# A change to a kernel

A Trainium2 kernel in Tile. Each change is traced through the code before it is run; then its result is given, and at the end why.

## The inputs

From the reference program:

~~~python
D_MODEL = 1024
BATCH = 1
SEQ = 1024
DEPTH = 1
DEC_BATCH = 8
DEC_SEQ = 8
PAST_LEN = 512
PAGE_SIZE = 128
N_BRANCH = 4
MIX_W = D_MODEL // 4
SB_HEADS = 4
SB_HD = MIX_W // SB_HEADS
SB_BLOCK = 128
SB_BIAS_INIT = -7.0
CONV_W = 3
RW_HD = 64
RW_HEADS = MIX_W // RW_HD
RW_DECAY_LORA = 32
RW_A_LORA = 32
RW_G_LORA = 64
RW_COLS = 3 * MIX_W + RW_DECAY_LORA + RW_A_LORA + RW_G_LORA
RW_GN_EPS = 64e-5
CHUNK = 128
SGU_GROUPS = 4
SGU_GD = MIX_W // SGU_GROUPS
N_MEM = 256
X_HEADS = 4
X_HD = D_MODEL // X_HEADS
D_FF = 4 * D_MODEL
ALPHA = (2 * DEPTH) ** 0.25
BETA = (8 * DEPTH) ** -0.25
LN_EPS = 1e-5
OFF_B = 3 * MIX_W
OFF_C = 6 * MIX_W
OFF_D = OFF_C + RW_COLS
IN_COLS = OFF_D + 2 * MIX_W
kernel_name = 'stickbreak_conv_rwkv7_sgu_hybrid_step'
~~~

The reference program's inputs, by name, type and shape:

~~~text
x_prompt: float32 [1, 1024, 1024]
x_sample: float32 [8, 8, 1024]
mem_prompt: float32 [1, 256, 1024]
cache_k: float32 [1, 40, 128, 4, 64]
cache_v: float32 [1, 40, 128, 4, 64]
page_table: int32 [8, 4]
cache_mem_k: float32 [1, 8, 256, 4, 256]
cache_mem_v: float32 [1, 8, 256, 4, 256]
state_conv: float32 [1, 8, 2, 256]
state_wkv: float32 [1, 8, 4, 64, 64]
state_shift: float32 [1, 8, 896]
w_in: float32 [1, 1024, 2944]
sb_bias: float32 [1, 4]
w_gate: float32 [1, 1024, 4096]
b_gate: float32 [1, 4096]
w_branch: float32 [1, 4, 256, 1024]
w_o: float32 [1, 1024, 1024]
conv_w: float32 [1, 3, 256]
rw_mu: float32 [1, 896]
rw_w0: float32 [1, 256]
rw_w2: float32 [1, 32, 256]
rw_a0: float32 [1, 256]
rw_a2: float32 [1, 32, 256]
rw_g2: float32 [1, 64, 256]
rw_kk: float32 [1, 256]
rw_ka: float32 [1, 256]
rw_rk: float32 [1, 4, 64]
rw_gn_g: float32 [1, 256]
rw_gn_b: float32 [1, 256]
sgu_ln_g: float32 [1, 256]
sgu_ln_b: float32 [1, 256]
sgu_ws: float32 [1, 4, 128, 128]
sgu_b: float32 [1, 4, 128]
w_mq: float32 [1, 1024, 1024]
w_mk: float32 [1, 1024, 1024]
w_mv: float32 [1, 1024, 1024]
w_mo: float32 [1, 1024, 1024]
w_up: float32 [1, 1024, 4096]
w_down: float32 [1, 4096, 1024]
ln1_g: float32 [1, 1024]
ln1_b: float32 [1, 1024]
ln2_g: float32 [1, 1024]
ln2_b: float32 [1, 1024]
ln3_g: float32 [1, 1024]
ln3_b: float32 [1, 1024]
~~~

## The kernel

This version passes the check below. Parts that the changes do not touch are left out, as marked.

~~~python
from contextlib import ExitStack
import numpy as np
import concourse.bass as bass
import concourse.tile as tile
from concourse import mybir
F32 = mybir.dt.float32
F32R = mybir.dt.float32r
I32 = mybir.dt.int32
AF = mybir.ActivationFunctionType
ALU = mybir.AluOpType
AX = mybir.AxisListType
PSUM = bass.MemoryType.PSUM
DRAM = bass.MemoryType.DRAM
T = 1088
NP = 1024
CH = ((0, 384), (384, 384), (768, 320))
DEC = float(np.exp(-0.5))
ALPHA = float(2.0 ** 0.25)
C_BG, C_CONV, C_MU, C_W0, C_A0, C_KK, C_KA, C_RK, C_GNG, C_GNB, C_SB = 0, 32, 38, 45, 47, 49, 51, 53, 55, 57, 59
NVEC = 63
CTEMPS = 7
HR = (slice(0, 64), slice(64, 128))
def sv(a, x):
    return a.rearrange("p (s x) -> p s x", x=x)
class Kern:
    def __init__(self, ctx, tc, I, O, dbg=None):
        self.ctx, self.tc, self.nc, self.I, self.O, self.dbg = ctx, tc, tc.nc, I, O, dbg
        self.wk2 = False
    def pool(self, name, bufs=1, **kw):
        if kw.get("space") is not DRAM:
            kw["reuse_waits"] = "tile"
        return self.tc.tile_pool(name=name, bufs=bufs, **kw)
    def g(self, name, shape=None, pool=None, dtype=F32):
        return (pool or self.gp).tile(shape or [128, 1152], dtype, name=name, tag="g")
# ... lines 35 to 37 left out
    def wk_ps(self, name="wk", tag="wk"):
        return self.psw.tile([128, 512], F32, name=name, tag=tag, bufs=2 if tag == "wk" and self.wk2 else None)
    def act_tables(self, after):
        ld = self.nc.scalar.preload_act_table_set("natural_log_exp_and_others")
        self.tc.add_manual_dep(ld.ins, after.ins.name, mybir.DependencyInfo(mybir.DependencyClass.NoSync, mybir.DependencyReason.DATA),
                               reason="the functions before it are in another set")
        return ld
    def split_w(self, src, eng=None, pool=None):
        nc = self.nc
        ph, pl = pool or (self.whi, self.wlo)
        raw = self.wraw.tile([128, 1024], F32, name="wraw", tag="raw")
# ... lines 49 to 54 left out
    def gemm_b(self, ps, n, w, x, kts=8, first=True, last=True):
# ... lines 56 to 62 left out
    def gemm_a(self, ps, n, t, act, w, kts=8):
# ... lines 64 to 84 left out
    def run(self):
        tc, nc, I, O = self.tc, self.nc, self.I, self.O
        ctx = self.ctx
        const = ctx.enter_context(self.pool("const"))
        self.dr = ctx.enter_context(self.pool("scratch", space=DRAM))
        self.wraw = ctx.enter_context(self.pool("wraw", 2))
# ... lines 91 to 94 left out
        self.sm = s_w.enter_context(self.pool("small", 2))
        self.lo_eng = nc.gpsimd
        ident = self.ident = const.tile([128, 128], F32, name="ident")
        vec = self.vec = const.tile([128, NVEC], F32, name="vec")
        eps = self.eps = const.tile([128, 4], F32, name="eps")
# ... lines 100 to 104 left out
        nc.sync.dma_start(vec, I["vec"])
        nc.sync.dma_start(ident, I["ident"])
        nc.vector.memset(eps[:, 0:1], 1e-5)
        nc.vector.memset(eps[:, 1:2], 64e-5)
        nc.vector.memset(eps[:, 2:3], 1.0)
        self.hC = self.dr.tile([128, 7, 1097], F32, name="hC")
        self.hD = self.dr.tile([128, 9, 512], F32, name="hD")
# ... lines 112 to 117 stand in the diff
        self.db = s_db.enter_context(self.pool("db", 3))
        s_c = ExitStack()
        self.tp = s_c.enter_context(self.pool("ctemps", 1, side="right"))
        cc = s_c.enter_context(self.pool("cC", side="right"))
        self.psw = s_c.enter_context(self.pool("psc", 1, space=PSUM))
        self.psa = s_c.enter_context(self.pool("psa", 1, space=PSUM))
        self.wk2 = True
        self.h_c(cc)
# ... lines 126 to 146 stand in the diff
        self.pw = s_pw.enter_context(self.pool("pw", 3))
        self.psw = s_m.enter_context(self.pool("psg", 3, space=PSUM))
        self.lo_eng = nc.vector
        mix = self.gates()
        s_x.close()
        s_pw.close()
        s_act = ExitStack()
# ... lines 154 to 158 left out
        self.psw = ctx.enter_context(self.pool("psw2", 4, space=PSUM))
# ... lines 160 to 162 left out
        nc, I = self.nc, self.I
# ... lines 164 to 171 left out
    def h_tile(self, src, chunks=(0, 1, 2), w=None):
# ... lines 173 to 179 left out
    def h_a(self):
        nc, I, O = self.nc, self.I, self.O
# ... lines 182 to 193 left out
        st = [self.g("stv", [128, 9, 128], self.db) for _ in range(2)]
# ... lines 195 to 205 left out
        for pr in range(2):
            nc.gpsimd.dma_start(self.vA[pr], st[pr].rearrange("p a b -> p (a b)"))
            nc.gpsimd.dma_start(O["v"][pr], st[pr].rearrange("p a b -> p (a b)"))
    def sb_chunk(self, ps, w, bias, carry, mask):
        nc = self.nc
        z, e, s = (self.ab.tile([128, 512], F32, name=x, tag=x) for x in ("z", "e", "s"))
        nc.scalar.activation(z[:, :w], ps, AF.Identity, bias=bias)
        nc.vector.tensor_scalar(e[:, :w], z[:, :w], 40.0, None, op0=ALU.min)
        nc.scalar.activation(e[:, :w], e[:, :w], AF.Exp)
        nc.scalar.activation(e[:, :w], e[:, :w], AF.Ln, bias=self.eps[:, 2:3])
        nc.vector.tensor_max(e[:, :w], z[:, :w], e[:, :w])
        if mask:
            mo, mw, m, neg = mask
            nc.vector.tensor_mul(e[:, mo:mo + mw], e[:, mo:mo + mw], m)
        rev = e[:, :w][:, ::-1]
        nc.vector.tensor_tensor_scan(s[:, :w][:, ::-1], rev, rev, carry if carry is not None else 0.0, op0=ALU.add, op1=ALU.max)
        nc.gpsimd.tensor_sub(z[:, :w], z[:, :w], s[:, :w])
        if mask:
# ... lines 224 to 334 stand in the diff
            col = lambda j: self.vec[:, C_CONV + 2 * j + pr:C_CONV + 2 * j + pr + 1]
            zp = self.g("zp", pool=db)
            smp = zp[:, 1026:1106].rearrange("p (s x) -> p s x", x=10)
            nc.vector.memset(zp[:, 0:2], 0.0)
            stc = self.sm.tile([128, 16], F32, name="stc", tag="stc")
# ... lines 340 to 366 left out
    def h_d(self):
        nc, I = self.nc, self.I
        for half in range(2):
            w = [self.split_w(I["w_d"][half * 2 + j]) for j in range(2)]
            wd = lambda kt: tuple(a[:, (kt % 4) * 256:(kt % 4) * 256 + 256] for a in w[kt // 4])
            for t0 in (0, 4, 8):
                st = self.g("stD", [128, 4, 256], self.db)
                nt = min(4, 9 - t0)
                for t in range(t0, t0 + nt):
                    ps = self.mm_ps()
                    self.gemm_a(ps, 256, t, self.xact, wd)
                    d = st[:, t - t0, :]
                    if t < 8:
                        nc.scalar.copy(d, ps[:, :256])
                    else:
                        nc.scalar.copy(d[0:64], ps[64:128, :256])
                        nc.vector.tensor_add(d[0:64], d[0:64], ps[0:64, :256])
# ... lines 384 to 390 stand in the diff
        nc.sync.dma_start(sb, I["sgu_b"])
        ws = dp.tile([128, 4, 128], F32, name="ws")
        nc.sync.dma_start(ws.rearrange("p a b -> p (a b)"), I["sgu_ws"])
        w8 = dp.tile([64, 4, 64], F32, name="ws8")
        nc.sync.dma_start(w8.rearrange("p a b -> p (a b)"), I["sgu_ws8"])
        tm = dp.tile([128, 192], F32, name="tmask")
# ... lines 397 to 438 stand in the diff
        for i in range(ng):
            nc.vector.bn_stats(st[:P, i, :], d[:, i * 512:min(n, i * 512 + 512)])
# ... lines 441 to 448 stand in the diff
    def ct(self, name, tag="t"):
        return self.tp.tile([128, 2, 264], F32, name=name, tag=tag, bufs=CTEMPS if tag == "t" else 4)
    def cf(self, name, n, tag="t"):
        return self.ct(name, tag).rearrange("p r n -> p (r n)")[:, :2 * n].rearrange("p (r n) -> p r n", n=n)
    def h_c(self, cc):
        nc, I, O = self.nc, self.I, self.O
# ... lines 455 to 457 left out
        st, w = {}, {}
# ... lines 459 to 462 left out
        def part(m, chunks):
            smp = sv(st[m][:, 1025:1097], 9)
# ... lines 465 to 473 left out
        order = (6, 2, 3, 0, 1, 4, 5)
# ... lines 475 to 489 left out
    def branch_c(self, cc):
        nc, I, O = self.nc, self.I, self.O
        vec = self.vec
        self.cc = cc
# ... lines 494 to 498 left out
        for t, x in ((cm, "cmask"), (self.lw, "lora"), (self.smask, "smask"), (self.te, "teye")):
            nc.sync.dma_start(t, I[x])
        nc.vector.tensor_scalar(self.omu, vec[:, C_MU:C_MU + 7], -1.0, 1.0, op0=ALU.mult, op1=ALU.add)
# ... lines 502 to 525 stand in the diff
        n, x, o, w = (64, 8, 1025, 72) if smp else (256, 64, 256 * c, 257)
        ns = n // x
        V = lambda q, pr: vec[:, q + pr:q + pr + 1]
        flat = lambda a: a.rearrange("p r n -> p (r n)")
        by = lambda a: a.rearrange("p r (s x) -> p (r s) x", x=x)
        d = {"c": c, "n": n, "x": x, "ns": ns}
# ... lines 532 to 552 left out
        sg, a = self.cf("sg", n), self.cf("aa", n)
        for rows, dst, b in ((slice(0, 32), sg, C_W0), (slice(32, 64), a, C_A0)):
            ps = self.wk_ps("lo")
            for pr in range(2):
                nc.tensor.matmul(ps[:, pr * 256:pr * 256 + n], self.lw[rows, 128 * pr:128 * pr + 128], tl[rows, :n], start=True, stop=True)
            for pr in range(2):
                last = nc.scalar.activation(dst[:, pr], ps[:, pr * 256:pr * 256 + n], AF.Sigmoid, bias=V(b, pr))
        self.act_tables(last)
# ... lines 561 to 569 stand in the diff
            nc.scalar.mul(kk[:, pr], k[:, pr], V(C_KK, pr))
        nc.scalar.activation(rn, kk, AF.Square)
        ps = headsum(rn)
        nc.vector.tensor_scalar(rn, ps, 1e-24, None, op0=ALU.max)
        nc.scalar.activation(rn, rn, AF.Ln)
        nc.scalar.activation(rn, rn, AF.Exp, scale=-0.5)
        nc.vector.tensor_mul(kk, kk, rn)
        at, bh, kh, v = (self.cf(q, n, "v") for q in ("at", "bh", "kh", "v"))
        rt = flat(cc.tile([128, 2, 256], F32, name="rt", tag="rt", bufs=2))[:, :2 * n].rearrange("p (r n) -> p r n", n=n)
        nc.vector.scalar_tensor_tensor(by(at), by(kk), -1.0, Pp[:, :, 0:x], op0=ALU.mult, op1=ALU.mult)
        nc.gpsimd.tensor_mul(bh, kk, a)
        nc.vector.tensor_mul(bh, bh, Pi)
        for pr in range(2):
            nc.vector.tensor_scalar(a[:, pr], a[:, pr], 1.0, V(C_KA, pr), op0=ALU.subtract, op1=ALU.mult)
        nc.vector.scalar_tensor_tensor(k, a, 1.0, k, op0=ALU.add, op1=ALU.mult)
# ... lines 585 to 592 stand in the diff
        nc.sync.dma_start(raw[:, :, :w], self.hC[:, 4:6, o:o + w])
        for i in range(2):
            mu, om = vec[:, C_MU + 4 + i:C_MU + 5 + i], self.omu[:, 4 + i:5 + i]
            if smp:
                cur, prev, out = sv(raw[:, i, 0:72], 9)[:, :, 1:9], sv(raw[:, i, 0:72], 9)[:, :, 0:8], sv(v[:, i], 8)
# ... lines 598 to 601 left out
        ps = headsum(r)
# ... lines 603 to 605 left out
        d.update(at=at, bh=bh, kh=kh, v=v, rt=rt)
        return d
    def c_blocks(self, d):
        nc, cm, cc = self.nc, self.cm, self.cc
        smp = d["c"] == 4
        nblk, nb = (1, 64) if smp else (2, 128)
        at, bh, kh, rt, v = (d[q] for q in ("at", "bh", "kh", "rt", "v"))
        tok = d["tok"] = cc.tile([128, 4, 4, 128], F32, name="tok", tag="tok", bufs=2)
        Mrb = d["Mrb"] = cc.tile([128, 4, 2, 128], F32, name="Mrb", tag="Mrb", bufs=2)
        U = d["U"] = cc.tile([128, 2, 2, 2, 64], F32, name="U", tag="U", bufs=2)
        Y = d["Y"] = cc.tile([128, 2, 256], F32, name="Y", tag="Y", bufs=2)
# ... lines 617 to 621 left out
        for pr in range(2):
# ... lines 623 to 645 left out
    def c_solve(self, d):
        nc, cc, c = self.nc, self.cc, d["c"]
        L = d["L"]
        Ld = self.dr.tile([4, 8, 32, 32], F32, name="Ld", tag=f"Ld{c}")
        Li = cc.tile([128, 32, 32], F32, name="Li", tag="Li")
        Ti = cc.tile([128, 8, 32], F32, name="Ti", tag="Ti")
        tp = cc.tile([128, 8, 32], F32, name="tpr", tag="tpr")
        for q in range(4):
            nc.sync.dma_start(Ld[q].rearrange("i s t -> s i t"), L[32 * q:32 * q + 32, :, :, 32 * q:32 * q + 32].rearrange("s b h t -> s (b h) t"))
        for e in range(4):
            nc.sync.dma_start(Li[32 * e:32 * e + 32], Ld.rearrange("q i s t -> (q i) s t"))
        if c < 4:
            Lf = L.rearrange("p b h t -> p (b h) t")
            nc.gpsimd.tensor_mul(Lf, Lf, self.cm[:, None, 384:512].to_broadcast([128, 8, 128]))
        nc.gpsimd.tensor_copy(Ti, self.te)
        nc.gpsimd.memset(Li.rearrange("p a b -> p (a b)")[:, 0::33], 1.0)
        tf = tp.rearrange("p a s -> p (a s)")
        for t in range(1, 32):
            h = t // 4 + 1
            tv = tf[:, :h * (t + 1)].rearrange("p (a s) -> p a s", s=t + 1)
            nc.vector.tensor_mul(tv, Ti[:, 0:h, 0:t + 1], Li[:, 0:t + 1, t:t + 1].rearrange("p s o -> p o s").to_broadcast([128, h, t + 1]))
            nc.vector.tensor_reduce(Ti[:, 0:h, t:t + 1], tv, axis=AX.X, op=ALU.add)
        Td = self.dr.tile([4, 8, 8, 4, 32], F32, name="Td", tag=f"Td{c}")
        for e in range(4):
            nc.sync.dma_start(Td[:, :, :, e, :].rearrange("q i l t -> (q i) l t"), Ti[32 * e:32 * e + 32])
        TT = d["TT"] = cc.tile([128, 8, 128], F32, name="TT", tag="TT")
        nc.gpsimd.memset(TT, 0.0)
        for q in range(4):
            nc.sync.dma_start(TT[32 * q:32 * q + 32, :, 32 * q:32 * q + 32], Td[q].rearrange("i l e t -> (l e) i t"))
    def c_uw(self, d):
        nc, cc = self.nc, self.cc
        smp = d["c"] == 4
        nblk, nb = (1, 64) if smp else (2, 128)
        TT, U, L = d["TT"], d["U"], d["L"]
        WT = d["WT"] = cc.tile([128, 2, 256], F32, name="WT", tag="WT")
# ... lines 681 to 696 left out
        for pr, b, pb, atok in work:
# ... lines 698 to 701 left out
            for hh in range(2):
                nc.tensor.matmul(ps[HR[hh], 128:128 + nb], atok[:, HR[hh]], TT[:nb, 2 * pb + hh, :nb], start=True, stop=True)
            nc.scalar.copy(U[:nb, b, :, pr, :], ps[:nb, 0:128].rearrange("p (h i) -> p h i", h=2))
            nc.scalar.copy(WT[:, pr, cs], ps[:, 128:128 + nb])
    def c_chain(self, d, S):
        nc, cc = self.nc, self.cc
        pairs = [(pr, hh) for pr in range(2) for hh in range(2)]
# ... lines 709 to 714 stand in the diff
            st = self.psa.tile([128, 2, 512], F32, name="st", tag="st")
            yps, sn = st[:, 0, 128:256], st[:, 1, 128:256]
            for pr, hh in pairs:
                nc.tensor.matmul(st[q, hh, cols(pr)], WT[HR[hh], pr, ts], S[HR[hh], pr, :], start=True, stop=True)
            nc.vector.tensor_add(two(SA)[q], st[q, :, 0:128], two(U[:, b])[q])
            tmp = cc.tile([128, 2, 64], F32, name="tmpS", tag="tmpS", bufs=2)
# ... lines 721 to 727 left out
            S2 = cc.tile([128, 2, 64], F32, name="S", tag="S", bufs=2)
# ... lines 729 to 733 left out
            S = S2
        return S
    def c_sample(self, d):
        nc, I, O, cm, cc = self.nc, self.I, self.O, self.cm, self.cc
        tok, Mrb, U, WT, rt, Y, pc = (d[q] for q in ("tok", "Mrb", "U", "WT", "rt", "Y", "pc"))
        for pr in range(2):
# ... lines 740 to 766 left out
    def c_norm(self, d):
        nc, vec, cc, n = self.nc, self.vec, self.cc, d["n"]
        V = lambda q, pr: vec[:, q + pr:q + pr + 1]
        c0 = NP if d["c"] == 4 else 256 * d["c"]
        Y = d["Y"][:, :, :n]
        q, bo = (cc.tile([128, 2, 256], F32, name=x, tag=x)[:, :, :n] for x in ("gnq", "bor"))
        nc.sync.dma_start(bo, self.bonus[:, :, c0:c0 + n])
        ps = self.wk_ps("gn")
        pv = ps[:, :2 * n].rearrange("p (r n) -> p r n", n=n)
        nc.tensor.matmul(pv, self.bones, Y, start=True, stop=True)
        nc.vector.scalar_tensor_tensor(Y, pv, -1.0 / 64, Y, op0=ALU.mult, op1=ALU.add)
        nc.scalar.activation(q, Y, AF.Square)
        ps = self.wk_ps("gn")
        pv = ps[:, :2 * n].rearrange("p (r n) -> p r n", n=n)
        nc.tensor.matmul(pv, self.bones, q, start=True, stop=True)
        nc.scalar.activation(q, pv, AF.Ln, bias=self.eps[:, 1:2], scale=1.0 / 64)
        nc.scalar.activation(q, q, AF.Exp, scale=-0.5)
        nc.vector.tensor_mul(Y, Y, q)
        for pr in range(2):
            nc.scalar.activation(Y[:, pr], Y[:, pr], AF.Identity, scale=V(C_GNG, pr), bias=V(C_GNB, pr))
        nc.gpsimd.tensor_add(Y, Y, bo)
        ps = self.wk_ps("gt")
        for pr in range(2):
# ... lines 790 to 796 stand in the diff
            raw = self.wraw.tile([128, 1024], F32, name="mraw", tag="raw")
            nc.sync.dma_start(raw, I["memT"][j])
            h = mp.tile([128, 4, 256], F32R, name=f"memh{j}")
            l = mp.tile([128, 4, 256], F32R, name=f"meml{j}")
            rv = raw.rearrange("p (k n) -> p k n", n=256)
            nc.scalar.copy(h, rv)
            nc.vector.tensor_sub(l, rv, h.bitcast(F32))
            mh.append(h)
            ml.append(l)
        x = lambda kt: (mh[kt // 4][:, kt % 4, :], ml[kt // 4][:, kt % 4, :])
        for m in range(8):
# ... lines 808 to 815 stand in the diff
                ps = self.mm_ps()
                tk = slice(t * 128, t * 128 + 128)
                steps = []
                for kt in range(8):
                    wh, wl = (a[:, (kt % 4) * 256:(kt % 4) * 256 + 256] for a in w[kt // 4])
                    xh, xl = x(kt)
# ... lines 822 to 829 stand in the diff
        order = (3, 1, 2, 0)
        def load(i):
            bh = [self.g("bhi", pool=mp, dtype=F32R) for _ in range(2)]
            bl = [self.g("blo", pool=mp, dtype=F32R) for _ in range(2)]
            for c, (c0, n) in enumerate(CH):
# ... lines 835 to 841 left out
        nxt = load(order[0])
        for gi, i in enumerate(order):
            bh, bl, pw = nxt
            for m in range(8):
                ms = slice(m * 128, m * 128 + 128)
                hi, lo = self.split_w(I["w_gate"][8 * i + m])
                if m == 4 and gi < 3:
                    nxt = load(order[gi + 1])
                for c, (c0, n) in enumerate(CH):
# ... lines 851 to 857 left out
                    sg = mp.tile([128, 384], F32, name="sg", tag="sg", bufs=3)
# ... lines 859 to 866 left out
        return self.split_w(src, pool=(self.pw, self.pw))
# ... lines 868 to 884 left out
        gb = [self.g("lng", [128, 1024]), self.g("lnb", [128, 1024])]
# ... lines 886 to 926 left out
    def softmax(self, ps, name="pT"):
        nc, sm = self.nc, self.sm
        v = ps.rearrange("p (h k) -> p h k", k=256)
        mx = sm.tile([128, 2], F32, name="mx", tag="mx")
        nc.vector.tensor_reduce(mx, v, axis=AX.X, op=ALU.max)
# ... lines 932 to 946 left out
    def rest(self, act):
        nc, I, O, ctx = self.nc, self.I, self.O, self.ctx
        self.whi = ctx.enter_context(self.pool("whi2", 4))
        self.wlo = ctx.enter_context(self.pool("wlo2", 4))
        self.sm = ctx.enter_context(self.pool("small2", 2))
        self.gp = ctx.enter_context(self.pool("g3", 11))
        rows = lambda d: (lambda t: d[t * 128:min(T, t * 128 + 128)])
# ... lines 954 to 961 stand in the diff
            nc.gpsimd.dma_start(self.x1d[t][:P], y[t][:P])
        x1 = self.to_act(y)
        q = [self.g("q") for _ in range(8)]
        at = self.new_act()
        sT = self.wk_ps("ssT")
# ... lines 967 to 976 left out
        def sample_weights():
            st = self.sm.tile([128, 512], F32, name="sT", tag="p")
# ... lines 979 to 1068 left out
        gb = [self.g("lng", [128, 1024]), self.g("lnb", [128, 1024])]
        for i in range(2):
            nc.sync.dma_start(gb[i], I["ln"][4 + i])
        for t in range(9):
            P = 128 if t < 8 else 64
# ... lines 1074 to 1078 left out
def _consts():
# ... lines 1080 to 1089 left out
    cm[:64, 512:576] = (c8 & (s < t))[:64, :64]
    cm[:64, 576:640] = (c8 & (s <= t))[:64, :64]
    cm[:64, 640:648] = np.arange(64)[:, None] // 8 == np.arange(8)[None]
# ... lines 1093 to 1105 stand in the diff
    sm = np.concatenate([np.arange(512) % 64 != 0, np.arange(128) % 8 != 0]).astype(f)
    return {"cmask": cm, "amask": am, "tmask": tm, "smask": np.tile(sm, (128, 1)), "teye": te.reshape(128, 8, 32), "ident": np.eye(128, dtype=f)}
def _prep(a):
    x = np.concatenate([a["x_prompt"][0], a["x_sample"].reshape(64, 1024)])
    xT = x.T.reshape(8, 128, T).transpose(1, 0, 2)
# ... lines 1111 to 1125 left out
    d["w_mv"] = quarter(a["w_mv"][0])
    d["w_up"] = _ktiles(a["w_up"][0], 128).reshape(32, 128, 1024)
    d["w_down"] = a["w_down"][0].reshape(32, 128, 1024)
# ... lines 1129 to 1136 stand in the diff
    cols = lambda v: v.reshape(-1, 128).T
    rep = lambda v: np.tile(v.reshape(1, -1), (128, 1))
    d["vec"] = np.concatenate([cols(a["b_gate"][0]), cols(a["conv_w"][0]), cols(a["rw_mu"][0]), cols(a["rw_w0"][0]),
                               cols(a["rw_a0"][0]), cols(a["rw_kk"][0]), cols(a["rw_ka"][0]), cols(a["rw_rk"][0]),
                               cols(a["rw_gn_g"][0]), cols(a["rw_gn_b"][0]), rep(a["sb_bias"][0])], 1)
    d["ln"] = np.stack([rep(a[k][0]) for k in ("ln1_g", "ln1_b", "ln2_g", "ln2_b", "ln3_g", "ln3_b")])
    d["sgu_ln"] = np.concatenate([rep(a["sgu_ln_g"][0]), rep(a["sgu_ln_b"][0])], 1)
    ws = a["sgu_ws"][0]
    d["sgu_ws"] = ws.transpose(2, 0, 1).reshape(128, 512)
    w8 = np.zeros((8, 8, 4, 8, 8), ws.dtype)
# ... lines 1147 to 1150 left out
    sb = np.zeros((128, 8), b.dtype)
    sb[:, 0:4] = b
    sb[:64, 4:8] = np.tile(b[:8], (8, 1))
# ... lines 1154 to 1161 left out
def _post(o):
    kT = o["kT"].reshape(256, T).T
    v = o["v"].reshape(2, 128, 9, 128).transpose(2, 1, 0, 3).reshape(1152, 256)
    mk = o["mkT"].transpose(1, 0, 2).reshape(1024, 256).T
    mv = o["mv"].transpose(1, 0, 2).reshape(256, 1024)
# ... lines 1167 to 1178 left out
    return tuple(np.ascontiguousarray(x) for x in out)
# ... lines 1180 to 1193 left out
~~~

## The check

Each version is built for the chip and then run in the instruction-level simulator with its race detector on. The run must end, and the outputs must be finite and agree with the reference within bounds. A version can fail by a data race, a semaphore race, a deadlock, NaN or inf, wrong values, a read of memory that it has not written, or a refusal by the build. The simulator fills memory that was never written with NaN and refuses most reads of bytes that still belong to an earlier tile. Tile gives a tile its slot at its first write; tiles of one tag take their slots in the order in which the code first writes them, while other ready work may be reordered; a deadlock over slots is found when the kernel is built. The race detector takes semaphore waits and drains, with what follows from them, as order. Queue order serves between TensorE's matmuls and transposes, except in the row-tile case below; on another engine it does not order a compute instruction's write after an earlier compute instruction's read, whatever the distance. It also counts as data races, when nothing orders them, two engines on one PSUM bank and 32-partition quadrant, reads included; two matmuls from different row tiles of one tiling mode into one bank and quadrant; and two Pool instructions in which different Q7 cores both read or both write the same 16 partitions, the cores being counted from each operand's start partition. A wait on an engine's compute instruction covers its earlier compute instructions. Most reads of SBUF or PSUM bytes last written under another tensor's name are refused, padding included.

## Change 1, to the kernel above

~~~diff
--- before.py
+++ after.py
@@ -112,6 +112,7 @@
         self.qk = self.dr.tile([4, 128, T], F32, name="qk")
         self.vA = self.dr.tile([2, 128, 1152], F32, name="vA")
         self.br = [self.dr.tile([2, 128, T], F32, name=f"br{i}") for i in range(4)]
+        self.mkv = self.dr.tile([2, 128, 2048], F32, name="mkv")
         self.bonus = self.dr.tile([128, 2, T], F32, name="bonus")
         self.x1d = self.dr.tile([9, 128, 1024], F32, name="x1d")
         s_db = ExitStack()
@@ -126,21 +127,21 @@
         self.branch_c(cc)
         self.wk2 = False
         s_c.close()
+        self.h_d()
         self.h_a()
-        self.h_d()
-        s_d = ExitStack()
-        self.psw = s_d.enter_context(self.pool("psdd", 2, space=PSUM))
-        self.branch_d(s_d.enter_context(self.pool("dD", side="right")))
-        s_d.close()
+        self.branch_b()
+        s_db.close()
         s_a = ExitStack()
         self.gp = s_a.enter_context(self.pool("gA", 6, side="right"))
-        self.ab = s_a.enter_context(self.pool("aslots", 4, side="right"))
+        self.ab = s_a.enter_context(self.pool("aslots", 3, side="right"))
         ca = s_a.enter_context(self.pool("cA", side="right"))
         self.psw = s_a.enter_context(self.pool("psA", 1, space=PSUM))
-        self.branch_a(ca)
+        with self.pool("dD", side="right") as dp:
+            self.branch_d(dp)
+            self.branch_a(ca)
+        with self.pool("memx") as mp:
+            self.mem_kv(mp)
         s_a.close()
-        self.branch_b()
-        s_db.close()
         s_m = ExitStack()
         self.mp = s_m.enter_context(self.pool("mixp", 16))
         s_pw = ExitStack()
@@ -224,111 +225,112 @@
             nc.gpsimd.tensor_add(z[:, mo:mo + mw], z[:, mo:mo + mw], neg)
         nc.scalar.activation(z[:, :w], z[:, :w], AF.Exp)
         return z, s
-    def transpose_sb(self, src, n):
+    def transpose_sb(self, blocks):
         nc = self.nc
         dst = self.ab.tile([128, 4, 128], F32, name="wT", tag="wT")
-        nb = (n + 127) // 128
-        rows = min(n, 128)
+        nb, rows = len(blocks), blocks[0].shape[-1]
         ps = self.psw.tile([128, 512], F32, name="wtp", tag="wtp", bufs=2)
-        for j in range(nb):
-            nc.tensor.transpose(ps[:rows, j * 128:j * 128 + 128], src[:, j * 128:j * 128 + rows], self.ident)
+        for j, b in enumerate(blocks):
+            nc.tensor.transpose(ps[:rows, j * 128:j * 128 + 128], b, self.ident)
         nc.vector.tensor_copy(dst[:rows, :nb, :], ps[:rows, :nb * 128].rearrange("p (j q) -> p j q", q=128))
         return dst
     def branch_a(self, ca):
         nc, I = self.nc, self.I
-        am = ca.tile([128, 385], F32, name="am")
+        am = ca.tile([128, 387], F32, name="am")
         nc.sync.dma_start(am, I["amask"])
-        pt = ca.tile([128, 32], I32, name="pt")
+        pt = ca.tile([128, 40], I32, name="pt")
         nc.sync.dma_start(pt, I["page_table"])
-        ptf = ca.tile([128, 32], F32, name="ptf")
+        ptf = ca.tile([128, 40], F32, name="ptf")
         nc.vector.tensor_copy(ptf, pt)
-        nc.vector.tensor_scalar(ptf, ptf, 128.0, am[:, 384:385], op0=ALU.mult, op1=ALU.add)
-        rows = ca.tile([128, 32], I32, name="rows")
+        nc.vector.tensor_scalar(ptf[:, 0:32], ptf[:, 0:32], 128.0, am[:, 384:385], op0=ALU.mult, op1=ALU.add)
+        nc.vector.tensor_scalar(ptf[:, 32:40], ptf[:, 32:40], 32.0, am[:, 385:386], op0=ALU.mult, op1=ALU.add)
+        rows = ca.tile([128, 40], I32, name="rows")
         nc.vector.tensor_copy(rows, ptf)
-        own = []
+        pairs, own = [], []
         for pr in range(2):
             qT, kT, v = self.g("qT"), self.g("kT"), self.g("v", [128, 9, 128])
             nc.sync.dma_start(qT[:, :T], self.qk[pr])
             nc.sync.dma_start(kT[:, :T], self.qk[2 + pr])
             nc.sync.dma_start(v.rearrange("p a b -> p (a b)"), self.vA[pr])
             nc.gpsimd.tensor_scalar(qT[:, :T], qT[:, :T], 0.125, None, op0=ALU.mult)
-            nc.scalar.preload_act_table_set("natural_log_exp_and_others")
-            for i in range(8):
-                n = (i + 1) * 128
-                yps = self.wk_ps("yps", "y")
-                carry = [None, None]
-                for o in range(i // 4 * 512, -1, -512):
-                    w = min(512, n - o)
-                    zps = [self.psw.tile([128, 512], F32, name="z", tag="z", bufs=3) for _ in range(2)]
-                    for hh in range(2):
-                        R = slice(64 * hh, 64 * hh + 64)
-                        nc.tensor.matmul(zps[hh][:, :w], qT[R, i * 128:i * 128 + 128], kT[R, o:o + w], start=True, stop=True)
-                    for hh in range(2):
-                        R = slice(64 * hh, 64 * hh + 64)
-                        wt, S = self.sb_chunk(zps[hh][:, :w], w, self.vec[:, C_SB + 2 * pr + hh:C_SB + 2 * pr + hh + 1], carry[hh],
-                                              (i * 128 - o, 128, am[:, 0:128], am[:, 128:256]) if carry[hh] is None else None)
-                        carry[hh] = S[:, 0:1]
-                        wT = self.transpose_sb(wt, w)
-                        for j in range(w // 128):
-                            nc.tensor.matmul(yps[R, 0:128], v[:, o // 128 + j, R], wT[:, j, :], start=o == i // 4 * 512 and j == 0,
-                                             stop=o == 0 and j == w // 128 - 1)
-                yo = self.ab.tile([128, 128], F32, name="yo", tag="yo")
-                nc.scalar.copy(yo, yps[:, 0:128])
-                nc.gpsimd.dma_start(self.br[0][pr][:, i * 128:i * 128 + 128], yo)
-            qx = ca.tile([128, 1152], F32, name=f"qx{pr}")
-            nc.gpsimd.memset(qx, 0.0)
-            qo = ca.tile([128, 128], F32, name=f"qo{pr}")
-            nc.gpsimd.memset(qo, 0.0)
+            pairs.append((qT, kT, v))
+            qb = ca.tile([128, 8, 2, 8], F32, name=f"qb{pr}")
+            nc.gpsimd.memset(qb, 0.0)
             for hh in range(2):
-                R = slice(64 * hh, 64 * hh + 64)
-                nc.vector.tensor_copy(qx[R, 64 * hh:64 * hh + 1088].rearrange("p (s x) -> p s x", x=136)[:, :, 0:8],
-                                      qT[R, NP:T].rearrange("p (s q) -> p s q", q=8))
-                nc.vector.tensor_copy(qo[R, 64 * hh:64 * hh + 64], qT[R, NP:T])
+                nc.vector.tensor_copy(qb[HR[hh], :, hh, :], sv(qT[HR[hh], NP:T], 8))
             kv = ca.tile([128, 192], F32, name=f"kv{pr}")
             nc.vector.tensor_copy(kv[:, 0:64], kT[:, NP:T])
             nc.vector.tensor_copy(kv[0:64, 64:192], v[0:64, 8, :])
-            own.append((qx, qo, kv))
-        self.sample_a(own, am, rows)
-    def sample_a(self, own, am, rows):
+            own.append((qb.rearrange("p s h q -> p (s h q)"), kv))
+        self.sample_a(own, am, rows, ca)
+        for pr in range(2):
+            qT, kT, v = pairs[pr]
+            for i4 in range(2):
+                yo = self.ab.tile([128, 4, 128], F32, name="yo", tag="yo", bufs=1)
+                for i in range(4 * i4, 4 * i4 + 4):
+                    n = (i + 1) * 128
+                    yps = self.wk_ps("yps", "y")
+                    carry = [None, None]
+                    for o in range(i // 4 * 512, -1, -512):
+                        w = min(512, n - o)
+                        zps = [self.psw.tile([128, 512], F32, name="z", tag="z", bufs=2) for _ in range(2)]
+                        for hh in range(2):
+                            nc.tensor.matmul(zps[hh][:, :w], qT[HR[hh], i * 128:i * 128 + 128], kT[HR[hh], o:o + w], start=True, stop=True)
+                        for hh in range(2):
+                            wt, S = self.sb_chunk(zps[hh][:, :w], w, self.vec[:, C_SB + 2 * pr + hh:C_SB + 2 * pr + hh + 1], carry[hh],
+                                                  (i * 128 - o, 128, am[:, 0:128], am[:, 128:256]) if carry[hh] is None else None)
+                            first, carry[hh] = carry[hh] is None, S[:, 0:1]
+                            wT = self.transpose_sb([wt[:, j * 128:j * 128 + 128] for j in range(w // 128)])
+                            for j in range(w // 128):
+                                nc.tensor.matmul(yps[:, HR[hh]], wT[:, j, :], v[:, o // 128 + j, HR[hh]], start=first and hh == 0 and j == 0,
+                                                 stop=o == 0 and j == w // 128 - 1)
+                    nc.vector.tensor_copy(yo[:, i % 4, :], yps[:, 0:128])
+                yT = self.transpose_sb([yo[:, j, :] for j in range(4)])
+                nc.gpsimd.dma_start(self.br[0][pr, :, i4 * 512:i4 * 512 + 512], yT.rearrange("p j q -> p (j q)"))
+    def sample_a(self, own, am, rows, ca):
         nc, I = self.nc, self.I
-        zp = [self.psw.tile([128, 512], F32, name="zp", tag="z", bufs=3) for _ in range(2)]
+        gather = lambda t, src, j: nc.gpsimd.indirect_dma_start(t, None, src, bass.IndirectOffsetOnAxis(ap=rows[:, j:j + 1], axis=0))
+        zT = [self.psw.tile([128, 4, 128], F32, name="zT", tag="z", bufs=2) for _ in range(2)]
         for s in range(8):
             for j in range(4):
-                kp = self.ab.tile([128, 256], F32, name="kp", tag="pg", bufs=4)
-                nc.gpsimd.indirect_dma_start(kp, None, I["kpages"], bass.IndirectOffsetOnAxis(ap=rows[:, 4 * s + j:4 * s + j + 1], axis=0))
+                kp = self.ab.tile([128, 256], F32, name="kp", tag="kp", bufs=4)
+                gather(kp, I["kpages"], 4 * s + j)
                 for pr in range(2):
-                    nc.tensor.matmul(zp[pr][:, 128 * j:128 * j + 128], own[pr][0][:, 128 * s:128 * s + 128], kp[:, 128 * pr:128 * pr + 128],
-                                     start=s == 0 and j == 0, stop=s == 7 and j == 3)
+                    nc.tensor.matmul(zT[pr][:, j, 16 * s:16 * s + 16], kp[:, 128 * pr:128 * pr + 128], own[pr][0][:, 16 * s:16 * s + 16],
+                                     start=True, stop=True)
         wTs, yps = [], []
         for pr in range(2):
-            qx, qo, kv = own[pr]
-            zo = self.psw.tile([128, 512], F32, name="zo", tag="z", bufs=3)
-            nc.tensor.matmul(zo[:, 0:64], qo, kv[:, 0:64], start=True, stop=True)
-            bias = self.sm.tile([128, 1], F32, name="sbb", tag="sbb")
-            for hh in range(2):
-                R = slice(64 * hh, 64 * hh + 64)
-                nc.vector.tensor_copy(bias[R], self.vec[R, C_SB + 2 * pr + hh:C_SB + 2 * pr + hh + 1])
+            qb, kv = own[pr]
+            zs = self.ab.tile([128, 4, 128], F32, name="zs", tag="zs", bufs=1)
+            nc.vector.tensor_copy(zs, zT[pr])
+            zp = self.psw.tile([128, 512], F32, name="zp", tag="wtp", bufs=2)
+            for j in range(4):
+                nc.tensor.transpose(zp[:, 128 * j:128 * j + 128], zs[:, j, :], self.ident)
+            zo = self.wk_ps("zo", "y")
+            nc.tensor.matmul(zo[:, 0:64], qb, kv[:, 0:64], start=True, stop=True)
+            bias = ca.tile([128, 1], F32, name=f"sbb{pr}")
+            sb = self.vec[:, C_SB + 2 * pr:C_SB + 2 * pr + 2]
+            nc.vector.tensor_sub(bias, sb[:, 1:2], sb[:, 0:1])
+            nc.vector.scalar_tensor_tensor(bias, bias, am[:, 386:387], sb[:, 0:1], op0=ALU.mult, op1=ALU.add)
             wo, S = self.sb_chunk(zo[:, 0:64], 64, bias, None, (0, 64, am[:, 256:320], am[:, 320:384]))
-            wp, _ = self.sb_chunk(zp[pr][:, :], 512, bias, S[:, 0:1], None)
-            wT, wTo = self.transpose_sb(wp, 512), self.transpose_sb(wo, 64)
+            wp, _ = self.sb_chunk(zp, 512, bias, S[:, 0:1], None)
+            wT, wTo = self.transpose_sb([wp[:, u::4] for u in range(4)]), self.transpose_sb([wo[:, 0:64]])
             wTs.append(wT)
-            y = self.psw.tile([128, 512], F32, name="yps", tag="z", bufs=3)
+            y = self.wk_ps("yps", "y") if pr == 0 else self.psw.tile([128, 512], F32, name="ysp", tag="d", bufs=1)
             nc.tensor.matmul(y[:, 0:128], kv[0:64, 64:192], wTo[0:64, 0, :], start=True, stop=False)
             yps.append(y)
-        cols = lambda a, s: a.rearrange("p (h x) -> p h x", x=64)[:, :, 8 * s:8 * s + 8]
         for s in range(8):
-            for j in range(4):
-                vp = self.ab.tile([128, 256], F32, name="vp", tag="pg", bufs=4)
-                nc.gpsimd.indirect_dma_start(vp, None, I["vpages"], bass.IndirectOffsetOnAxis(ap=rows[:, 4 * s + j:4 * s + j + 1], axis=0))
+            vp = self.ab.tile([128, 4, 256], F32, name="vp", tag="vp", bufs=1)
+            gather(vp.rearrange("p u f -> p (u f)"), I["vpages"], 32 + s)
+            for u in range(4):
                 for pr in range(2):
-                    nc.tensor.matmul(cols(yps[pr][:, 0:128], s), vp[:, 128 * pr:128 * pr + 128], cols(wTs[pr][:, j, :], s),
-                                     start=False, stop=s == 7 and j == 3)
+                    nc.tensor.matmul(yps[pr][:, 16 * s:16 * s + 16], vp[:, u, 128 * pr:128 * pr + 128], wTs[pr][:, u, 16 * s:16 * s + 16],
+                                     start=False, stop=s == 7 and u == 3)
         for pr in range(2):
-            yo = self.ab.tile([128, 64], F32, name="yos", tag="yos")
+            yo = self.ab.tile([128, 64], F32, name="yos", tag="yos", bufs=2)
             for hh in range(2):
-                R = slice(64 * hh, 64 * hh + 64)
-                nc.scalar.copy(yo[R], yps[pr][R, 64 * hh:64 * hh + 64])
-            nc.gpsimd.dma_start(self.br[0][pr][:, NP:T], yo)
+                nc.vector.tensor_copy(sv(yo[HR[hh]], 8), yps[pr][HR[hh], 0:128].rearrange("p (s h q) -> p s h q", h=2, q=8)[:, :, hh, :])
+            nc.gpsimd.dma_start(self.br[0][pr, :, NP:T], yo)
     def branch_b(self):
         nc, I, O, db = self.nc, self.I, self.O, self.db
         for pr in range(2):
@@ -384,7 +386,7 @@
                 P = 128 if t0 < 8 else 64
                 nc.gpsimd.dma_start(self.hD[:P, t0:t0 + nt, half * 256:half * 256 + 256], st[:P, :nt])
     def branch_d(self, dp):
-        nc, I, O, db = self.nc, self.I, self.O, self.db
+        nc, I, O = self.nc, self.I, self.O
         gb = dp.tile([128, 2, 256], F32, name="sgln")
         nc.sync.dma_start(gb.rearrange("p a b -> p (a b)"), I["sgu_ln"])
         sb = dp.tile([128, 8], F32, name="sgub")
@@ -397,42 +399,32 @@
         nc.sync.dma_start(tm, I["tmask"])
         nc.vector.tensor_mul(ws, ws, tm[:, None, 0:128].to_broadcast([128, 4, 128]))
         nc.vector.tensor_mul(w8, w8, tm[0:64, None, 128:192].to_broadcast([64, 4, 64]))
-        u, v = [], []
-        for i, (t0, nt) in enumerate(((0, 4), (4, 4), (8, 1))):
-            P = 128 if t0 < 8 else 64
-            for hf, lst in enumerate((u, v)):
-                d = dp.tile([128, nt, 256], F32, name=f"uv{hf}{i}")
-                nc.sync.dma_start(d[:P], self.hD[:P, t0:t0 + nt, hf * 256:hf * 256 + 256])
-                nc.scalar.activation(d[:P], d[:P], AF.Gelu_apprx_tanh)
-                lst.append(d)
-        for t in range(9):
-            P = 128 if t < 8 else 64
-            self.layer_norm(v[t // 4][:P, t % 4, :], P, 256, gb[:P, 0, :], gb[:P, 1, :])
-        nc.gpsimd.dma_start(O["chunk_v"], v[2][0:64, 0, :])
-        for g in range(4):
-            e = slice(64 * g, 64 * g + 64)
-            ps = self.wk_ps()
-            for hf in range(2):
-                pv = ps[:, 256 * hf:256 * hf + 256].rearrange("p (c e) -> p c e", e=64)
-                nc.tensor.matmul(pv, ws[:, g, :], v[hf][:, :, e], start=True, stop=True)
-                nc.vector.scalar_tensor_tensor(u[hf][:, :, e], pv, sb[:, g:g + 1], u[hf][:, :, e], op0=ALU.add, op1=ALU.mult)
-            ps = self.wk_ps()
-            nc.tensor.matmul(ps[0:64, 0:64], w8[:, g, :], v[2][0:64, 0, e], start=True, stop=True)
-            nc.vector.scalar_tensor_tensor(u[2][0:64, 0, e], ps[0:64, 0:64], sb[0:64, 4 + g:5 + g], u[2][0:64, 0, e],
-                                           op0=ALU.add, op1=ALU.mult)
-        for pr in range(2):
-            f = slice(128 * pr, 128 * pr + 128)
-            yT = dp.tile([128, T], F32, name="yTD", tag="yTD", bufs=2)
-            for hf in range(2):
-                ps = self.wk_ps()
-                for j in range(4):
-                    nc.tensor.transpose(ps[:, j * 128:j * 128 + 128], u[hf][:, j, f], self.ident)
-                nc.scalar.copy(yT[:, hf * 512:hf * 512 + 512], ps)
-            ps = self.wk_ps()
-            nc.tensor.transpose(ps[:, 0:64], u[2][0:64, 0, f], self.ident[0:64, 0:64])
-            nc.scalar.copy(yT[:, NP:T], ps[:, 0:64])
-            nc.gpsimd.dma_start(self.br[3][pr], yT)
-    def layer_norm(self, d, P, n, g, b, eng2=None):
+        for t0, nt in ((0, 4), (4, 4), (8, 1)):
+            P, w, b0 = (128, ws, 0) if t0 < 8 else (64, w8, 4)
+            u, v = (dp.tile([128, 4, 256], F32, name=x, tag=x) for x in ("du", "dv"))
+            for hf, d in enumerate((u, v)):
+                nc.sync.dma_start(d[:P, :nt], self.hD[:P, t0:t0 + nt, hf * 256:hf * 256 + 256])
+                last = nc.scalar.activation(d[:P, :nt], d[:P, :nt], AF.Gelu_apprx_tanh)
+            self.act_tables(last)
+            for t in range(nt):
+                self.layer_norm(v[:P, t, :], P, 256, gb[:P, 0, :], gb[:P, 1, :])
+            if t0 == 8:
+                nc.gpsimd.dma_start(O["chunk_v"], v[0:64, 0, :])
+            for g in range(4):
+                e = slice(64 * g, 64 * g + 64)
+                ps = self.psw.tile([128, 512], F32, name="dg", tag="d", bufs=1)
+                pv = ps[:P, 0:64 * nt].rearrange("p (c e) -> p c e", e=64)
+                nc.tensor.matmul(pv, w[:, g, :], v[:P, :nt, e], start=True, stop=True)
+                nc.vector.scalar_tensor_tensor(u[:P, :nt, e], pv, sb[:P, b0 + g:b0 + g + 1], u[:P, :nt, e], op0=ALU.add, op1=ALU.mult)
+            for pr in range(2):
+                ps = self.psw.tile([128, 512], F32, name="dtr", tag="d", bufs=1)
+                for j in range(nt):
+                    nc.tensor.transpose(ps[:, j * 128:j * 128 + P], u[:P, j, 128 * pr:128 * pr + 128], self.ident[:P, :P])
+                n = 512 if nt == 4 else 64
+                yT = dp.tile([128, 512], F32, name="yTD", tag="yTD", bufs=2)
+                nc.scalar.copy(yT[:, :n], ps[:, :n])
+                nc.gpsimd.dma_start(self.br[3][pr, :, t0 * 128:t0 * 128 + n], yT[:, :n])
+    def layer_norm(self, d, P, n, g, b):
         nc = self.nc
         ng = (n + 511) // 512
         st = self.sm.tile([128, 2, 6], F32, name="bn", tag="bn")
@@ -441,8 +433,8 @@
         mv = self.sm.tile([128, 2], F32, name="mv", tag="bnmv")
         nc.vector.bn_aggr(mv[:P], st[:P, :ng, :])
         rs = self.sm.tile([128, 1], F32, name="rs", tag="bnrs")
-        nc.scalar.activation(rs[:P], mv[:P, 1:2], AF.Sqrt, bias=self.eps[:P, 0:1])
-        nc.vector.reciprocal(rs[:P], rs[:P])
+        nc.scalar.activation(rs[:P], mv[:P, 1:2], AF.Ln, bias=self.eps[:P, 0:1])
+        nc.scalar.activation(rs[:P], rs[:P], AF.Exp, scale=-0.5)
         nc.vector.tensor_scalar(d, d, mv[:P, 0:1], rs[:P], op0=ALU.subtract, op1=ALU.mult)
         nc.vector.tensor_mul(d, d, g)
         nc.gpsimd.tensor_add(d, d, b)
@@ -502,24 +494,23 @@
         self.bones = cm[:, 0:128]
         S = cc.tile([128, 2, 64], F32, name="S", tag="S", bufs=2)
         nc.vector.memset(S, 0.0)
-        D = [self.c_pre(0)]
-        for c in range(5):
-            d = D[c]
-            if c == 0:
-                self.c_blocks(d)
-                self.c_solve(d)
-            if c < 4:
-                D.append(self.c_pre(c + 1))
+        order = (0, 4, 1, 2, 3)
+        d = self.c_pre(0)
+        self.c_blocks(d)
+        self.c_solve(d)
+        for i, c in enumerate(order):
+            nxt = self.c_pre(order[i + 1]) if i < 4 else None
             self.c_uw(d)
             if c < 4:
                 S = self.c_chain(d, S)
-                self.c_blocks(D[c + 1])
-                self.c_solve(D[c + 1])
             else:
                 self.c_sample(d)
+            if nxt:
+                self.c_blocks(nxt)
+                self.c_solve(nxt)
             self.c_norm(d)
-            if c == 3:
-                nc.gpsimd.dma_start(O["p_wkv"], S)
+            d = nxt
+        nc.gpsimd.dma_start(O["p_wkv"], S)
     def c_pre(self, c):
         nc, vec, cc = self.nc, self.vec, self.cc
         smp = c == 4
@@ -561,9 +552,23 @@
         k = shifted(2, 2, "xk")
         nc.vector.tensor_tensor_scan(flat(sg), self.smask[:, 512:640] if smp else self.smask[:, 0:512], flat(sg), 0.0, op0=ALU.mult, op1=ALU.add)
         Pp = flat(self.ct("Pp"))[:, :2 * ns * (x + 1)].rearrange("p (s x) -> p s x", x=x + 1)
-        nc.gpsimd.memset(Pp[:, :, 0:1], 1.0)
-        nc.scalar.activation(Pp[:, :, 1:x + 1], by(sg), AF.Exp, scale=-DEC)
-        nc.scalar.activation(sg, sg, AF.Exp, scale=DEC)
+        pc = d["pc"] = cc.tile([128, 2, 8], F32, name="pc", tag="pc", bufs=2)
+        sx = by(sg)
+        if smp:
+            nc.gpsimd.memset(Pp[:, :, 0:1], 0.0)
+            nc.vector.tensor_copy(Pp[:, :, 1:x + 1], sx)
+            nc.gpsimd.tensor_copy(pc, sx[:, :, x - 1].rearrange("p (r s) -> p r s", r=2))
+        else:
+            mid = sx[:, :, 31:32]
+            nc.vector.tensor_sub(Pp[:, :, 1:x + 1], sx, mid.to_broadcast([128, 2 * ns, x]))
+            nc.gpsimd.tensor_scalar(Pp[:, :, 0:1], mid, -1.0, None, op0=ALU.mult)
+            end, m4 = (a.rearrange("p (r s) -> p r s", r=2) for a in (Pp[:, :, x], sx[:, :, 31]))
+            nc.gpsimd.tensor_add(pc[:, :, 0:3], end[:, :, 0:3], m4[:, :, 1:4])
+            nc.gpsimd.tensor_copy(pc[:, :, 3:4], end[:, :, 3:4])
+            nc.gpsimd.tensor_copy(pc[:, :, 4:5], m4[:, :, 0:1])
+        nc.scalar.activation(pc[:, :, 0:8 if smp else 5], pc[:, :, 0:8 if smp else 5], AF.Exp, scale=-DEC)
+        nc.scalar.activation(sx, Pp[:, :, 1:x + 1], AF.Exp, scale=DEC)
+        nc.scalar.activation(Pp, Pp, AF.Exp, scale=-DEC)
         Pi = sg
         kk, rn = self.cf("kkv", n), self.cf("rn", n)
         for pr in range(2):
@@ -585,8 +590,6 @@
         nc.gpsimd.tensor_mul(kh, k, Pi)
         r = shifted(0, 2, "xr")
         nc.vector.tensor_mul(by(rt), by(r), Pp[:, :, 1:x + 1])
-        pc = d["pc"] = cc.tile([128, 2, 8], F32, name="pc", tag="pc", bufs=2)
-        nc.gpsimd.tensor_copy(pc[:, :, :ns], Pp[:, :, x].rearrange("p (r s) -> p r s", r=2))
         for pr in range(2):
             nc.vector.scalar_tensor_tensor(r[:, pr], r[:, pr], V(C_RK, pr), k[:, pr], op0=ALU.mult, op1=ALU.mult)
         raw = self.ct("raw")
@@ -709,6 +712,9 @@
         two = lambda a: a.rearrange("p h r i -> p h (r i)")
         cols = lambda pr: slice(64 * pr, 64 * pr + 64)
         tok, Mrb, U, WT, rt, Y, pc = (d[q] for q in ("tok", "Mrb", "U", "WT", "rt", "Y", "pc"))
+        S2 = cc.tile([128, 2, 64], F32, name="S", tag="S", bufs=2)
+        nc.vector.tensor_mul(S2, S, pc[:, :, 4:5].to_broadcast([128, 2, 64]))
+        S = S2
         for kx in range(4):
             b, q, ts = kx // 2, HR[kx % 2], slice(64 * kx, 64 * kx + 64)
             SA = cc.tile([128, 2, 2, 64], F32, name="SA", tag="SA", bufs=2)
@@ -790,7 +796,7 @@
             nc.tensor.matmul(ps[:, pr * n:pr * n + n], self.lw[64:128, 128 * pr:128 * pr + 128], d["tl"][64:128, :n], start=True, stop=True)
         nc.vector.tensor_mul(Y, Y, ps[:, :2 * n].rearrange("p (r n) -> p r n", n=n))
         nc.gpsimd.dma_start(self.br[2][:, :, c0:c0 + n].rearrange("r p n -> p r n"), Y)
-    def mem_kv(self, mk, mv, mp):
+    def mem_kv(self, mp):
         nc, I, O = self.nc, self.I, self.O
         mh, ml = [], []
         for j in range(2):
@@ -808,8 +814,10 @@
             hi, lo = self.split_w(I["w_mk"][m])
             ps = self.mm_ps()
             self.gemm_b(ps, 256, lambda kt: (hi[:, kt * 128:kt * 128 + 128], lo[:, kt * 128:kt * 128 + 128]), x)
-            nc.scalar.copy(mk[:, m, :], ps[:, :256])
-        nc.gpsimd.dma_start(O["mkT"], mk)
+            st = mp.tile([128, 256], F32, name="mst", tag="mst", bufs=2)
+            nc.scalar.copy(st, ps[:, :256])
+            for o in (self.mkv[0][:, m * 256:m * 256 + 256], O["mkT"][:, m, :]):
+                nc.sync.dma_start(o, st)
         for qd in range(4):
             w = [self.split_w(I["w_mv"][qd, j]) for j in range(2)]
             for t in range(2):
@@ -822,8 +830,10 @@
                     steps += [(xh[:, tk], wh), (xl[:, tk], wh), (xh[:, tk], wl)]
                 for i, (p, q) in enumerate(steps):
                     nc.tensor.matmul(ps[:, :256], p, q, start=i == 0, stop=i == len(steps) - 1)
-                nc.scalar.copy(mv[:, t, qd * 256:qd * 256 + 256], ps[:, :256])
-        nc.gpsimd.dma_start(O["mv"], mv)
+                st = mp.tile([128, 256], F32, name="mst", tag="mst", bufs=2)
+                nc.scalar.copy(st, ps[:, :256])
+                for o in (self.mkv[1][:, t * 1024 + qd * 256:t * 1024 + qd * 256 + 256], O["mv"][:, t, qd * 256:qd * 256 + 256]):
+                    nc.sync.dma_start(o, st)
     def gates(self):
         nc, I, mp = self.nc, self.I, self.mp
         mix = [self.g("mix", pool=mp) for _ in range(8)]
@@ -954,8 +964,8 @@
         s_mk = ExitStack()
         pm = s_mk.enter_context(self.pool("mkv"))
         mk, mv = pm.tile([128, 8, 256], F32, name="mk"), pm.tile([128, 2, 1024], F32, name="mv")
-        with self.pool("memx") as mp:
-            self.mem_kv(mk, mv, mp)
+        nc.sync.dma_start(mk.rearrange("p m n -> p (m n)"), self.mkv[0])
+        nc.sync.dma_start(mv.rearrange("p m n -> p (m n)"), self.mkv[1])
         y = self.out_proj(act, I["w_o"], rows(I["xtok"]), 0)
         for t in range(9):
             P = 128 if t < 8 else 64
@@ -1093,13 +1103,13 @@
     te = np.zeros((4, 32, 8, 32), f)
     for u in range(32):
         te[u % 4, :, u // 4, u] = 1
-    am = np.zeros((128, 385), f)
-    am[:, 384] = i
+    am = np.zeros((128, 387), f)
     am[:, 0:128] = t < s
     am[:, 128:256] = np.where(t < s, 0.0, -1e30)
-    own = ((s % 64) // 8 == t // 8) & (t % 8 < s % 8)
+    own = (s // 16 == t // 8) & (t % 8 < s % 8)
     am[:, 256:320] = own[:, :64]
     am[:, 320:384] = np.where(own, 0.0, -1e30)[:, :64]
+    am[:, 384], am[:, 385], am[:, 386] = i, i % 32, i // 8 % 2
     tm = np.zeros((128, 192), f)
     tm[:, 0:128] = s <= t
     tm[:64, 128:192] = (c8 & (s <= t))[:64, :64]
@@ -1129,8 +1139,9 @@
     d["memT"] = a["mem_prompt"][0].T.reshape(2, 4, 128, 256).transpose(0, 2, 1, 3).reshape(2, 128, 1024)
     ck = a["cache_k"][0]
     d["kpages"] = ck.reshape(40, 128, 2, 128).transpose(0, 3, 2, 1).reshape(5120, 256)
-    d["vpages"] = a["cache_v"][0].reshape(5120, 256)
-    d["page_table"] = np.tile(a["page_table"].reshape(1, 32), (128, 1))
+    d["vpages"] = a["cache_v"][0].reshape(1280, 1024)
+    pt = a["page_table"]
+    d["page_table"] = np.concatenate([np.tile(pt.reshape(1, 32), (128, 1)), np.repeat(pt.T, 32, 0)], 1)
     cmk = a["cache_mem_k"][0]
     d["cmk"] = cmk.reshape(8, 256, 2, 2, 2, 128).transpose(0, 2, 5, 3, 4, 1).reshape(8, 2, 128, 1024)
     d["cmv"] = a["cache_mem_v"][0].reshape(8, 2, 128, 1024)
~~~

### Trace

1. The hunks, in order.
- `self.mkv`: new DRAM tile [2,128,2048].
- `run`: `h_d`, `h_a`, `branch_b`, then `s_db.close()`; `aslots` goes from 4 bufs to 3; `psA` stays at 1 buf and now also serves `branch_d`; `mem_kv` moves inside `s_a`.
- `transpose_sb`: takes a list of blocks.
- `branch_a`: `am` has 387 columns, `pt`/`ptf`/`rows` have 40; six `g` tiles stay live; `qb` replaces `qx`/`qo`; `sample_a` runs before the prompt loops; `z` bufs=2; `yo` is [128,4,128] with bufs=1.
- `sample_a`: PSUM tags `z` (2), `wtp` (2), `y` (pool default), `d` (1); SBUF tags `kp`, `zs`, `vp`.
- `branch_d`: one loop over three groups, PSUM tag `d`.
- `layer_norm`: Ln and Exp replace Sqrt and reciprocal.
- `branch_c`: order 0,4,1,2,3, `d` and `nxt` live.
- `c_pre`: decay centred on token 31, `pc` widened to five columns. `c_chain`: an initial rescale of `S`.
- `mem_kv`: `mst` staging, two DMAs per piece. `rest` loads `mk`/`mv` from `mkv`.
- Host: masks, `vpages` as [1280,1024], page table of 40 columns.

2. Pools in `run`. `h_d` and `branch_b` use `self.db`, which closes only after `branch_b`. `stv` in `h_a` also lies in `db`. Nothing printed after `s_db.close()` uses `db`: `branch_d` drops the name. PSUM tags of `psA`: `y` 1, `z` 2, `wtp` 2, `d` 1, which is 6 banks. Before it was `y` 1, `z` 3, `wtp` 2, also 6. The count is unchanged, so the bank budget closes. The SBUF total cannot be formed, since pools in the omitted lines are still open; `aslots` shrinks its four main tags by 4 × 2048 = 8192 bytes and `db` frees at least 3 × 4608 bytes.

3. `transpose_sb`. For `wp[:, u::4]` each block is [128,128], so rows=128, nb=4. For `wo[:, 0:64]` rows=64, nb=1, and `ps[:64, 0:128]` is copied to `dst[:64, :1]`. The only reader takes `wTo[0:64, 0, :]`. No unwritten byte is read.

4. `branch_a` setup. `gA` has 6 slots, and the two passes take qT, kT, v twice, six tiles. No other `self.g` call on `self.gp` is printed between there and the end of `s_a`. `qb` is zeroed, then filled per head in column order (s,h,q), 128 columns. `rows[:, 32+s]` is page·32 + i%32, with the page taken from `np.repeat(pt.T, 32, 0)`, partition i giving page i//32. `vpages` row page·32+r holds tokens 4r..4r+3. Partition p, part u is therefore token 4p+u of the sequence, which `wp[:, u::4]` matches.

5. `sample_a`, first loop. `zT[pr]` takes both `z` slots. Each matmul writes `zT[pr][:, j, 16s:16s+16]` with start=True. The Trainium skill's PSUM page says that such a matmul clears bits and not data, and no slice is accumulated later, so all 32 slices survive.

6. `sample_a`, second loop, slots at pr=0. `zs` copies `zT[0]`; `zp` takes one `wtp` slot. `zo = self.wk_ps("zo", "y")`: `wk_ps` gives bufs=2 only for tag `wk` with `wk2` true, otherwise None, so tag `y` gets the pool's bufs, which is 1 from `self.pool("psA", 1, space=PSUM)`. zo(0) holds the one `y` slot. Its last reader is the Identity activation of `sb_chunk(zo[:, 0:64], ...)`, after which it is released. Then `y = self.wk_ps("yps", "y") if pr == 0` takes the same slot, first written by `nc.tensor.matmul(y[:, 0:128], kv[0:64, 64:192], wTo[0:64, 0, :], start=True, stop=False)`. That write depends on wTo(0), which depends on zo(0) having been read. So pr=0 goes through.

7. Slots at pr=1. `zo = self.wk_ps("zo", "y")` is called again and first written by `nc.tensor.matmul(zo[:, 0:64], qb, kv[:, 0:64], ...)`. Tag `y` is written in code order zo(0), yps(0), zo(1). Can yps(0) be released before zo(1) is written? It stays in the list `yps`. Its later accessors are the matmuls `yps[pr][:, 16 * s:16 * s + 16]` for s=0..7, u=0..3, and the final `tensor_copy` from `yps[pr][HR[hh], 0:128]`.

8. Do those accessors of yps(0) need zo(1)? The `vp` tile has bufs=1. The s=0 `vp` is read for pr=0 by wTs[0] and for pr=1 by wTs[1]. The s=1 gather needs the slot back, so it needs the pr=1 matmuls of s=0, whose operand is wTs[1]. wTs[1] is the transpose of wp(1), computed with carry `S[:, 0:1]` from `sb_chunk(zo...)` of pr=1, which reads zo(1). The chain is: zo(1) write → slot of yps(0) → final copy of yps(0) → matmul at s=7 → `vp` slot → pr=1 matmul at s=0 → wTs[1] → carry S → zo(1). That is a closed cycle.

9. Could reordering of ready work break it? It could not hoist zo(1) before yps(0), since tiles of a tag are first written in code order, and every link of the chain is a data or slot dependency. The one-slot count is exact: the second output was moved to tag `d` for pr=1, but the second zo stays on `y`. The cycle is on every schedule.

10. The other tags in that loop. `wT` has 3 slots: wT(0) is held, wTo(0) is released after its matmul, wT(1) takes the third, wTo(1) takes wTo(0)'s. `wtp` has 2 slots, and zp is released after its activation. `d`: the tiles of `branch_d` are released before ysp. These close.

11. Prompt loop. `yps[:, HR[hh]]` gets start only at `first and hh == 0 and j == 0`. The bank's bits are cleared for all columns, so the first hh=1 matmul finds clear bits and overwrites. At the next `o`, `first` is False and it accumulates. This is sound.

12. `c_pre` and `c_chain`. Pp becomes s−mid and Pi its inverse; `pc[0:3]` is (end−mid)+next mid, `pc[3]` the last end−mid, `pc[4]` the first mid. `S*pc[4]` starts each chunk, which is consistent. Order 0,4,1,2,3 leaves the prompt state `S` untouched during chunk 4. With the `S` tag at 2 bufs, each S2 needs only the older tile released.

13. `mem_kv` and `rest`. The eight m pieces of 256 columns fill 2048 columns of `mkv[0]`; `mkv[1]` gets t·1024+qd·256 for 2 × 4 pieces, also full. `mk` and `mv` are read back under the same layout.

14. Weighing. No shape or operand refusal shows in the printed lines, and the decay rewrite, the bank count and the paging arithmetic all close. The single fault found is the one-slot PSUM tag `y`, asked for by zo(1) while yps(0) is live. It is certain, and it is met when the slots are scheduled, before any value is computed. The forecast is a deadlock found by the build.

Verdict before the run: it deadlocks (chance of passing: 3 in 100).

### Result

The version deadlocked.

~~~text
DeadlockException: Deadlock detected!
Tile vp_5435 (needed by I-5438, InstDMACopy from kernel.py::292) is waiting for a slot of tag 'vp' (without tag= or offset=, a tile's tag is its name) of pool 'aslots' (bufs=1); all of that tag's slots are held by vp_5423.
Tile z_5571 (needed by I-5573, InstMatmult from kernel.py::278) is waiting for a slot of tag 'z' (without tag= or offset=, a tile's tag is its name) of pool 'psA' (bufs=2); all of that tag's slots are held by z_5529, z_5530.
Tile zo_5381 (needed by I-5382, InstMatmult from kernel.py::310) is waiting for a slot of tag 'y' of pool 'psA' (bufs=1); all of that tag's slots are held by yps_5372.
Tile braw_7329 (needed by I-7330, InstDMACopy from kernel.py::847) is waiting for a slot of tag 'raw' of pool 'wraw' (bufs=2); all of that tag's slots are held by braw_7317, braw_7323.
If the tiles on a line above must be live at the same time, raise bufs= for their tag or give some of them another tag.
  line 1201, in kernel: with tile.TileContext(nc) as tc:
~~~

## Trying a fix

Steps 6 to 9 found this fault: `zo_5381` waits for tag `y` of `psA` (bufs=1), held by `yps_5372`, and `vp_5435` waits behind `vp_5423` in the same cycle. The repair must give `zo` a slot that no accumulator holds; tag `z` frees one after `zs` copies `zT[0]`, so no bank is added.

~~~diff
--- before.py
+++ after.py
@@ -307,5 +307,5 @@
             for j in range(4):
                 nc.tensor.transpose(zp[:, 128 * j:128 * j + 128], zs[:, j, :], self.ident)
-            zo = self.wk_ps("zo", "y")
+            zo = self.psw.tile([128, 512], F32, name="zo", tag="z", bufs=2)
             nc.tensor.matmul(zo[:, 0:64], qb, kv[:, 0:64], start=True, stop=True)
             bias = ca.tile([128, 1], F32, name=f"sbb{pr}")
~~~

zo(0) takes the slot of zT[0] once `zs` is copied. zo(1) needs only zo(0) or zT[1] read, and no accumulator sits on tag `z`. Tag `y` then carries yps(0) and afterwards the prompt tiles, so the cycle opens. The waits on `z_5571` and `braw_7329` are likely downstream. The PSUM count stays at 6 banks. The risk left is a hidden fault: a race, or the values of the new paging and decay, neither of which the build reached. Chance of passing: 77 in 100.

The patched version stopped with an error in the simulator.

~~~text
RuntimeError: I-5568: start=False matmul into yps_5528 outside an open accumulation group in that PSUM bank (none started, already stopped, or the data belongs to another group): missing start=True?
~~~

### A second try, on top of the first

The deadlock is gone and the kernel builds; the run now shows a second fault that it hid. In the prompt loop both heads accumulate into one bank, `yps_5528`. The change starts the group only at `first and hh == 0 and j == 0`, but keeps `stop=o == 0 and j == w // 128 - 1` without `hh`. For i=0, o=0 and w=128, so head 0's only matmul both opens and closes the group. Head 1's matmul, start=False, then finds it already stopped: that is I-5568, and step 11 looked only at the starts. For every i the stop comes before head 1's last block. The stop must fall on the last matmul of both heads. A start for head 1 would instead clear head 0's bits while it still accumulates when i is 4 or more. The groups of `sample_a` stop once per bank, at s=7, u=3.

~~~diff
--- before.py
+++ after.py
@@ -284,5 +284,5 @@
                             for j in range(w // 128):
                                 nc.tensor.matmul(yps[:, HR[hh]], wT[:, j, :], v[:, o // 128 + j, HR[hh]], start=first and hh == 0 and j == 0,
-                                                 stop=o == 0 and j == w // 128 - 1)
+                                                 stop=o == 0 and hh == 1 and j == w // 128 - 1)
                     nc.vector.tensor_copy(yo[:, i % 4, :], yps[:, 0:128])
                 yT = self.transpose_sb([yo[:, j, :] for j in range(4)])
~~~

Each `yps` bank now has one start, at head 0's first block, and one stop, at head 1's last block with o=0, so every start=False matmul lies inside an open group. The old `zp` tiles grouped disjoint columns under one start in the same way and passed. No slot or byte changes. What remains is later in the run: a race, or wrong values in the decay, `mem_kv` or the page layout, which steps 4, 12 and 13 found consistent. Chance of passing: 80 in 100.

The patched version passed the check.

The deadlock is gone and all outputs agree with the reference; nothing was run on a chip. Moving `zo` cures the cycle and gives up only early use of the `z` slots. The `stop` edit satisfies the simulator's group rule. "The groups of `sample_a` stop once per bank" is false for `zT`: each of a bank's 32 matmuls starts and stops its own. The `raw` wait was a guess at left-out lines, borne out.

## Why change 1 failed

The deciding rule is the one on slots, as the check gives it: a tag's tiles are first written in code order, within its `bufs`. Before the change, `zo` and both outputs of `sample_a` used the three slots of tag `z`, and the prompt's `yps` had `y` to itself.

The second fault is a rule of the simulator, as the message puts it: a matmul with start=False, written as those of this kernel are, must fall inside a group that is open in its PSUM bank. One start that serves two column ranges needs one stop, on the last matmul of both. Before the change each head wrote its own partitions `R`, so its own quadrants, with its own start and stop. The Trainium skill's PSUM page says that the last-matmul flag has no observable effect on hardware and that a matmul without the first flag overwrites where the bit is clear. The sums on a chip would thus not depend on where the stop falls; that edit answers the check.

On a chip. The build stops while the instructions are being ordered, so no program exists and nothing reaches a chip.

The trace in hindsight. The forecast was right. Steps 6 to 8 decided it, and step 9's doubt about reordering is settled by the stop of the build. Step 11 holds for the starts and the sums, but it did not look at the stops, where the run then failed; the weighing in step 14, a single fault, was therefore too narrow. The values in steps 4, 5, 11, 12 and 13 were run in the patched version and agree with the reference within the bounds. The SBUF total in step 2 rested on pools in left-out lines and was rightly not formed; the patched version fits.

To carry over. When a change lets a short-lived tile and a long-lived accumulator share the slots of one tag, write out that tag's first writes in code order, over all trips of a loop. Then check whether the accumulator can finish without a later tile of the tag that waits for its slot. Where two accumulations share one start in a bank, check the stop as well: for the simulator's group rule it belongs on the last matmul of both.
